# A change to a kernel

A Trainium2 kernel in raw Bass. Each change is traced through the code before it is run; then its result is given, and at the end why.

## The inputs

From the reference program:

~~~python
D_MODEL = 1024
BATCH = 1
SEQ = 512
DEPTH = 2
BLOCK = 128
A_WIDTH = D_MODEL // 2
A_HEAD_DIM = 64
A_HEADS = A_WIDTH // A_HEAD_DIM
A_KV_HEADS = A_HEADS // 4
WINDOW = 128
B_WIDTH = D_MODEL - A_WIDTH
SSM_GROUP = 16
SSM_GROUPS = B_WIDTH // SSM_GROUP
SSM_STATE = 64
DT_MIN = 0.001
DT_MAX = 0.1
C_WIDTH = D_MODEL
C_HEADS = A_HEADS
C_HEAD_DIM = C_WIDTH // C_HEADS
C_KV_HEADS = C_HEADS // 4
IDX_HEADS = 8
IDX_DIM = 64
TOPK_MAX = 256
NUM_BUCKETS = 32
REL_MAX_DIST = 1024
EPS = 1e-6
NEG_INF = -1e30
EVEN_SPLITS = (A_WIDTH, A_KV_HEADS * A_HEAD_DIM, A_KV_HEADS * A_HEAD_DIM, A_WIDTH, B_WIDTH, B_WIDTH)
ODD_SPLITS = (C_WIDTH, C_KV_HEADS * C_HEAD_DIM, C_KV_HEADS * C_HEAD_DIM, C_WIDTH,
              IDX_HEADS * IDX_DIM, IDX_DIM, IDX_HEADS)
N_EVEN = (DEPTH + 1) // 2
N_ODD = DEPTH // 2
HEAD_DIM = 64
N_HEADS_TOTAL = D_MODEL // HEAD_DIM
N_MEM_HEADS = 4
N_MIX_HEADS = N_HEADS_TOTAL - N_MEM_HEADS
D_MIX = N_MIX_HEADS * HEAD_DIM
MEM_TOKENS = 256
D_FF = 2816
def setup_inputs(seed=0):
    out = dict(first_inputs(seed))
    for name, value in second_inputs(seed + 1).items():
        if name != "x":
            out[name + "_2"] = value
    return out
def setup_inputs(seed=0):
    import zlib
    import numpy as np
    out = dict(_drawn_inputs(seed))
    spreads = {}
    factors = {'norm_g': 3.103,
     'ev_q_norm_g': 8.0,
     'ev_k_norm_g': 8.0,
     'ev_sinks': 4.864,
     'ev_ssm_log_dt': 3.827,
     'ev_ssm_a_re': 200.0,
     'ev_ssm_a_im': 3.757,
     'ev_ssm_b_re': 4.757,
     'ev_ssm_b_im': 4.728,
     'ev_ssm_c_re': 4.676,
     'ev_ssm_c_im': 4.864,
     'ev_glu_b': 8.0,
     'od_q_norm_g': 8.0,
     'od_k_norm_g': 8.0,
     'norm_mem_2': 4.65,
     'conv_b_2': 18.815,
     'norm_ffn_2': 3.645,
     'b_forget_2': 54.024}
    for name, (base, spread) in spreads.items():
        noise = np.random.default_rng([zlib.crc32(name.encode()), seed]).standard_normal(out[name].shape)
        drawn = base * np.exp(spread * noise) if base else spread * noise
        out[name] = __import__('jax').numpy.asarray(drawn.astype(out[name].dtype))
    for name, factor in factors.items():
        out[name] = (out[name] * factor).astype(out[name].dtype)
    return out
~~~

## The kernel

This version passes the check below. Parts that the changes do not touch are left out, as marked.

~~~python
import math
from contextlib import ExitStack
import numpy as np
import concourse.bass as bass
from concourse import mybir
F32 = mybir.dt.float32
F32R = mybir.dt.float32r
BF16 = mybir.dt.bfloat16
I32 = mybir.dt.int32
ALU = mybir.AluOpType
ACT = mybir.ActivationFunctionType
P = 128
S = 512
T = S // P
D = 1024
KD = D // P
# ... lines 17 to 20 left out
AH, AD, AKV = 8, 64, 2
CH, CD, CKV = 8, 128, 2
# ... lines 23 to 26 left out
FH, FD = 12, 64
# ... lines 28 to 42 left out
    def at(self, n):
        return self.base + n
# ... lines 45 to 49 left out
    def at(self, n):
        return self.base + n
class Weights:
# ... lines 53 to 78 left out
    def fetch(self, slot, buffer, kk, nn, pieces):
        self.arrived[buffer] += 16 * len(pieces) * (kk * nn // PIECE if buffer == THIRD else 1)
        self.raws.append((slot, buffer, kk, nn, pieces, self.free[buffer]))
        return self.arrived[buffer]
    def take_slot(self, kk, nn, r, need, lo_by_pool, hi_by_act):
        n = len(self.slots)
        self.slots.append((kk, nn, r, need))
        self.lo_by_pool.append(int(lo_by_pool))
        self.hi_by_pool.append(int(not hi_by_act))
# ... lines 88 to 261 left out
def block_kernel(nc, t, out):
    ctx = ExitStack()
    with ctx:
# ... lines 265 to 269 left out
        def wide(w, c0, width, kd=KD):
            first = len(W.slots)
            for c in range(c0, c0 + width, 256):
                n = min(256, c0 + width - c)
                W.add(kd, n, [(0, tiles(w, 0, kd)[:, :, c:c + n])])
            return first
# ... lines 276 to 283 left out
        AW, CW, FW = AH * AD, CH * CD, FH * FD
        u0 = AW + 256 + 512
        w_ev_u = [wide(ev, u0, 128), wide(ev, u0 + 128, 128), wide(ev, u0 + 256, 256)]
        w_ev_q = wide(ev, 0, AW)
        w_ev_k = len(W.slots)
        W.add(KD, 2 * AD, [(0, tiles(ev, 0, KD)[:, :, AW:AW + 2 * AD])])
        w_ev_ga = [wide(ev, AW + 256, 256), 0]
        w_ev_v = wide(ev, AW + 128, 128)
        w_ev_ga[1] = wide(ev, AW + 512, 256)
        w_ev_gb = [wide(ev, AW + 256 + 1024, 256), wide(ev, AW + 256 + 1280, 128), 0]
# ... lines 294 to 296 left out
        w_ev_gb[2] = wide(ev, AW + 256 + 1408, 128)
        w = deep(t["ev_w_out"][0], 0, KD)
        w_ev_out = [[w, w + 1], [w + 2, w + 3]]
        w_od_qi = [wide(od, 2 * CW + 512, 256), 0]
        w_od_ki = len(W.slots)
        ki0 = 2 * CW + 512 + IH * ID
        W.add(KD, ID + IH, [(0, tiles(od, 0, KD)[:, :, ki0:ki0 + ID + IH])])
        w_od_qi[1] = wide(od, 2 * CW + 512 + 256, 256)
        w_od_k = wide(od, CW, 256)
        w_od_q = wide(od, 0, CW)
        w_od_v = wide(od, CW + 256, 256)
        w_od_gate = wide(od, CW + 512, CW)
        def deep_half(w, half, k_first, k_tiles):
            first = len(W.slots)
            for k in range(k_first, k_first + k_tiles, 4):
                kk = min(4, k_first + k_tiles - k)
                W.add(kk, 512, [(0, tiles(w, k, kk)[:, :, half * 512:half * 512 + 512])])
            return first
        w_od_out = [deep_half(t["od_w_out"][0], 0, 0, KD), 0]
        w_mem_k, w_mem_v, w_q, w_k, w_v, w_qm, w_out = ([0, 0] for _ in range(7))
        PARTS = ((0, 6), (6, 8), (14, 8))
        w_up, w_down = {}, {}
        for layer in range(2):
            w_mem_k[layer] = wide(t["w_mem_kv_2"][layer], 0, 256)
            w_mem_v[layer] = wide(t["w_mem_kv_2"][layer], 256, 256)
        w_od_out[1] = deep_half(t["od_w_out"][0], 1, 0, KD)
        for layer in range(2):
            w_in = (fox, dil)[layer]
            w_q[layer], w_k[layer], w_v[layer] = [0] * 3, [0] * 3, [0] * 3
            w_q[layer][0] = wide(w_in, 0, 256)
# ... lines 327 to 334 stand in the diff
                w_v[layer][i] = wide(w_in, 2 * FW + 256 * i, 256)
            w_out[layer] = deep(t["w_out_2"][layer], 0, KD)
            for part, (u0, units) in enumerate(PARTS):
                w_up[layer, part] = len(W.slots)
                down = tiles(t["w_down_2"][layer], u0, units)
                quarters = {f"{odd + 1}{half + 1}": down[:, odd::2, half * 512:half * 512 + 512] for odd in range(2) for half in range(2)}
                up = tiles(t["w_up_2"][layer], 0, KD)
                for i in range(u0, u0 + units):
                    if i == u0 + units - 2:
                        arrived_12 = W.add_first_quarter(units // 2, quarters["12"])
                    W.add(KD, 256, [(0, up[:, :, i * P:(i + 1) * P]), (P, up[:, :, DFF + i * P:DFF + (i + 1) * P])], i >= SPLIT, part > 0 and i == u0)
                w_down[layer, part] = W.add_group(units // 2, quarters, arrived_12)
        h = sb("h", [P, T, D])
        h_at = nc.sbuf_base - T * D * 4
        x_hi = sb("x_hi", [P, KD, S], F32R)
        x_lo = sb("x_lo", [P, KD, S], F32R)
        col = sb("col", [P, C_COLS])
        ident = sb("ident", [P, P])
        head_sum = sb("head_sum", [P, 3])
        head_sel32, head_sel = sb("head_sel32", [LO + FH, FH]), sb("head_sel", [LO + FH, FH], F32R)
        eps_col = sb("eps_col", [P, 1])
        pih_col = sb("pih_col", [P, 1])
        neg_sink = sb("neg_sink", [P, AH])
        glu_half = sb("glu_half", [P, 16])
        seam_stat = sb("seam_stat", [P, 3, T])
        ps = ctx.enter_context(nc.psum_tensor("ps", [P, 8, 512], F32))
        bias_rows = nc.dram_tensor("bias_rows", [2, AH, BX], F32, kind="Internal")
        decay_rows = nc.dram_tensor("decay_rows", [FH, 7, P], F32, kind="Internal")
        dve_link, act_link = sig("dve_link"), sig("act_link")
# ... lines 364 to 424 left out
        class Seam:
            def __init__(self, out_, gain, banks, normed):
                self.out, self.gain, self.banks, self.normed = out_, gain, banks, normed
                self.rooted, self.inverted, self.scaled = tally("norm_rooted", T), tally("norm_inverted", T), tally("norm_scaled", T)
                self.turned, self.hi_ready, self.x_ready = tally("norm_turned", 8), tally("norm_hi", 8), tally("norm_x", 2 * KD)
# ... lines 430 to 433 left out
            def turn(self, pe, tile):
                pe.wait_ge(self.scaled.s, self.scaled.at(tile + 1))
                for k in range(KD):
                    mm = pe.transpose(self.bank(k)[:, (tile % 2) * P:(tile % 2) * P + P], self.normed[:, tile % 2, k * P:(k + 1) * P],
                                      ident[:, :])
                    if tile % 2 == 1 and k % 2 == 1:
                        mm.then_inc(self.turned.s, 1)
# ... lines 441 to 474 left out
            def scalar(self, act):
                link = linker(act, act_link)
                normed = self.normed
                def scaled(tile):
                    act.wait_ge(self.out.added.s, self.out.added.at(4 + tile + 1))
                    if tile >= 2:
                        act.wait_ge(self.turned.s, self.turned.at(4 if tile == 3 else 1))
# ... lines 482 to 487 left out
                def hi(half):
                    for k in range(4, KD):
                        act.wait_ge(self.turned.s, self.turned.at(4 * half + k // 2 + 1))
# ... lines 491 to 497 left out
            def vector(self, dve):
# ... lines 499 to 508 left out
                def high_low(k, half):
                    dve.wait_ge(self.turned.s, self.turned.at(4 * half + k // 2 + 1))
# ... lines 511 to 560 left out
        class Entry(Seam):
            def __init__(self, gain, banks, normed, arrived):
                self.gain, self.banks, self.normed = gain, banks, normed
                self.rooted, self.inverted, self.scaled = tally("norm_rooted", T), tally("norm_inverted", T), tally("norm_scaled", T - 1)
                self.turned, self.hi_ready, self.x_ready = tally("norm_turned", 8), tally("norm_hi", 2 * KD), tally("norm_x", 2 * KD)
                self.arrived, self.second_squared, self.second_scaled = arrived, sem("entry_squared"), sem("entry_scaled")
            def turn_two(self, pe, first):
# ... lines 568 to 570 left out
                for k in range(KD):
# ... lines 572 to 574 left out
                    if k % 2 == 1:
                        mm.then_inc(self.turned.s, 1)
# ... lines 577 to 601 left out
            def scalar(self, act, cols_in):
                link = linker(act, act_link)
                def squared(tile):
                    act.wait_ge(self.arrived[tile], 16)
                    if tile >= 2:
                        act.wait_ge(self.turned.s, self.turned.at(4))
# ... lines 608 to 615 left out
                def hi(half):
                    for k in range(KD):
                        act.wait_ge(self.turned.s, self.turned.at(4 * half + k // 2 + 1))
# ... lines 619 to 661 left out
        class EvenLayer:
# ... lines 663 to 665 left out
            def __init__(self):
# ... lines 667 to 678 left out
                self.inv, self.rows = place("a_inverse", 72, [P, T, LO + FH]), place("a_rows", 86, [LO + FH, S], F32R)
                self.pick = place("a_pick", 30, [LO + FH, FH, AD], F32R)
# ... lines 681 to 718 left out
                self.root_ready, self.inv_turned, self.inv_high, self.inv_split = (
                    tally("head_" + n, 1) for n in ("rooted", "turned", "high", "split"))
                self.inv_ready, self.spread = tally("head_inverted", 2), tally("head_spread", 6)
                self.scaled, self.turned, self.copied, self.summed, self.freed, self.glu_summed = (
                    sem("a_" + n) for n in ("scaled", "turned", "copied", "summed", "freed", "glu_summed"))
# ... lines 724 to 730 left out
                for i, (slot, j) in enumerate(((w_ev_u[0], 0), (w_ev_u[1], 0), (w_ev_u[2], 0), (w_ev_u[2], 1))):
                    b.append((slot, j, 4 + i))
# ... lines 733 to 746 left out
                for i, s in enumerate((-1, 1, 2, 3, 4, 5, 14, 14)):
                    self.gate_fill.setdefault(s, []).append((self.gate_first + i // 2, 4 * (i % 2)))
# ... lines 749 to 795 left out
            def tensor(self, pe):
# ... lines 797 to 875 left out
                def turn_inverse():
                    pe.wait_ge(self.inv_ready.s, self.inv_ready.at(2))
                    for tile in range(T):
                        mm = pe.transpose(ps[0:LO + FH, 6, tile * P:(tile + 1) * P], self.inv[:, tile, :], ident[:, :])
# ... lines 880 to 944 left out
            def attend(self, pe):
# ... lines 946 to 957 left out
                def turn(s):
# ... lines 959 to 969 left out
                    mm.then_inc(self.turned, 1)
# ... lines 971 to 1047 left out
            def scalar(self, act):
                link = linker(act, act_link)
                def evacuate(m, dst, func=ACT.Copy):
                    slot, j, bank = self.units[m]
                    if m < 4:
                        act.wait_ge(W.used, slot + 1)
                    elif self.ends(m):
                        act.wait_ge(W.used, slot + 1)
                    else:
                        act.wait_ge(self.block_done, self.told(m))
                    act.activation(dst, ps[:, bank, :], func).then_inc(self.evacuated, 1)
# ... lines 1059 to 1093 left out
                def evacuate_t(j):
                    evacuate(self.unit("t", j), self.bt[:, j // 2, j % 2, :])
                def evacuate_q(i):
                    evacuate(self.q_unit(i), self.q[:, i, :])
# ... lines 1098 to 1128 left out
                act.activation(self.pick[:, :, :], head_sel32[:, :].unsqueeze(2).to_broadcast([LO + FH, FH, AD]), ACT.Copy)
                evacuate(17, self.ga[0][:, :])
# ... lines 1131 to 1136 left out
                act.activation(self.rows[:, :], ps[0:LO + FH, 6, :], ACT.Copy).then_inc(self.inv_high.s, 1)
                spread_c(4)
                evacuate(18, self.ga[1][:, :])
                evacuate(19, self.tm[:, :, :, :].rearrange("p k d n -> p (k d n)"))
# ... lines 1141 to 1143 left out
                evacuate(20, self.vt)
                evacuate(21, self.ga[2][:, :])
# ... lines 1146 to 1148 left out
                evacuate(22, self.ga[3][:, :])
                act.wait_ge(self.y_made, 1)
                evacuate(23, self.v[:, :, :].rearrange("p t d -> p (t d)"))
# ... lines 1152 to 1159 left out
            def soft(self, act):
# ... lines 1161 to 1170 left out
                def copy(s):
# ... lines 1172 to 1176 left out
                    act.wait_ge(self.turned, s + 1)
# ... lines 1178 to 1233 left out
            def vector(self, dve):
# ... lines 1235 to 1394 left out
                dve.tensor_tensor(self.rows[LO:LO + FH, :], ps[LO:LO + FH, 6, :], self.rows[LO:LO + FH, :].bitcast(F32),
# ... lines 1396 to 1405 left out
            def weigh(self, dve):
                link = linker(dve, dve_link)
                def logits(s):
# ... lines 1409 to 1413 left out
                    for e in range(2):
                        hd, u = 2 * pair + e, (2 * s + e) % 4
                        if s >= 2:
                            dve.wait_ge(self.turned, s - 1)
# ... lines 1418 to 1505 left out
        def at(name, kb, shape, dt=F32):
            return at_a(name, 10 + kb, shape, dt)
        class OddLayer:
# ... lines 1509 to 1518 left out
            def __init__(self, seam, out_):
# ... lines 1520 to 1527 left out
                self.inv, self.rows = place("od_inverse", 48.25, [P, T, LO + FH]), place("od_rows", 70, [LO + FH, S], F32R)
# ... lines 1529 to 1538 left out
                self.root_ready, self.inv_turned, self.inv_high, self.inv_split = (
                    tally("head_" + n, 1) for n in ("rooted", "turned", "high", "split"))
                self.inv_ready, self.spread = tally("head_inverted", 2), tally("head_spread", 10)
                self.scored, self.logged, self.expd, self.scaled = (sem("o_" + n) for n in ("scored", "logged", "expd", "scaled"))
                self.turned, self.copied, self.summed, self.freed, self.made = (
                    sem("o_" + n) for n in ("turned", "copied", "summed", "freed", "made"))
# ... lines 1545 to 1548 left out
                for i, (slot, j) in enumerate(rest):
                    b.append((slot, j, i % 3))
                for i in range(3, 8):
                    b.append((w_od_gate + i // 2, i % 2, 3 if i % 2 else 7))
# ... lines 1553 to 1556 left out
                self.fill = {}
                n = 0
                for u in range(self.OUT[0]):
                    eighths = min(self.FILL[u % T], 4 * KD - n)
                    self.fill[u] = [(self.gate_unit + 4 + i // KD, i % KD) for i in range(n, n + eighths)]
                    n += eighths
                self.ready_at = {m: u for u, pieces in self.fill.items() for m, k in pieces if k == KD - 1}
# ... lines 1564 to 1583 left out
            def tensor(self, pe):
# ... lines 1585 to 1626 left out
                def turn_inverse():
                    pe.wait_ge(self.inv_ready.s, self.inv_ready.at(2))
                    for tile in range(T):
                        mm = pe.transpose(ps[0:LO + FH, 3, tile * P:(tile + 1) * P], self.inv[:, tile, :], ident[:, :])
                    mm.then_inc(self.inv_turned.s, 1)
                def spread(i):
# ... lines 1633 to 1637 left out
                    pe.matmul(ps[:, 4 + i % 4, :], head_sel[:, i:i + 1].to_broadcast([LO + FH, P]), self.rows[:, :],
# ... lines 1639 to 1671 left out
            def attend(self, pe):
# ... lines 1673 to 1685 left out
                def turn(u):
# ... lines 1687 to 1692 left out
                    mm.then_inc(self.turned, 1)
# ... lines 1694 to 1707 left out
                for u in range(n):
# ... lines 1709 to 1711 left out
                    for m, k in self.fill.get(u, ()):
# ... lines 1713 to 1735 left out
            def scalar(self, act):
# ... lines 1737 to 1743 left out
                def evacuate(m, dst, func=ACT.Copy):
                    act.activation(dst, done(m), func).then_inc(self.evacuated, 1)
# ... lines 1746 to 1761 left out
                for m in range(2):
                    evacuate(m, self.qi[:, m, :])
# ... lines 1764 to 1770 left out
                for n in range(24):
                    m = self.ki_unit + 1 + n // 2
                    if n % 2 == 1:
                        i = m - self.k_unit
                        evacuate(m, self.qi[:, m - 1, :] if i < 0 else self.qk[:, i, :])
# ... lines 1776 to 1779 left out
                evacuate(self.v_unit, self.v[:, 0:2, :].rearrange("p t d -> p (t d)"))
# ... lines 1781 to 1783 left out
                evacuate(self.v_unit + 1, self.v[:, 2:4, :].rearrange("p t d -> p (t d)"))
                for i in range(2):
                    evacuate(self.gate_unit + i, self.gate[:, i, :], ACT.Silu)
                act.wait_ge(self.inv_turned.s, self.inv_turned.at(1))
                act.activation(self.rows[:, :], ps[0:LO + FH, 3, :], ACT.Copy).then_inc(self.inv_high.s, 1)
                evacuate(self.gate_unit + 2, self.gate[:, 2, :], ACT.Silu)
# ... lines 1790 to 1792 left out
            def soft(self, act):
# ... lines 1794 to 1799 left out
                def copy(u):
# ... lines 1801 to 1803 left out
                    act.wait_ge(self.turned, u + 1)
# ... lines 1805 to 1819 left out
            def vector(self, dve):
# ... lines 1821 to 1856 left out
                dve.memset(self.inv[:, :, LO + 10:LO + FH], 0.0)
# ... lines 1858 to 1860 left out
                dve.tensor_tensor(self.rows[LO:LO + FH, :], ps[LO:LO + FH, 3, :], self.rows[LO:LO + FH, :].bitcast(F32),
# ... lines 1862 to 1868 left out
            def weigh(self, dve):
                link = linker(dve, dve_link)
                def logits(u):
                    hd, qb = self.steps[u]
                    w = (qb + 1) * P
                    if u >= 4:
                        dve.wait_ge(self.turned, u - 3)
# ... lines 1876 to 1939 left out
        class Memory:
            def __init__(self, X, Y, open_):
# ... lines 1942 to 1947 left out
                self.turned, self.hi_ready, self.ready = tally("norm_turned", 4), tally("norm_hi", 4), tally("norm_x", 2 * KD)
# ... lines 1949 to 1956 left out
            def scalar(self, act):
# ... lines 1958 to 1966 left out
                for k in range(4, KD):
                    act.wait_ge(self.turned.s, self.turned.at(k // 2 + 1))
# ... lines 1969 to 1977 left out
            def tensor(self, pe):
                pe.wait_ge(self.scaled.s, self.scaled.at(2))
                for k in range(KD):
                    for i in range(2):
                        mm = pe.transpose(self.bank(k)[:, i * P:(i + 1) * P], self.tiles[:, i, k * P:(k + 1) * P], ident[:, :])
                    if k % 2 == 1:
                        mm.then_inc(self.turned.s, 1)
# ... lines 1985 to 2000 left out
                            pe.wait_ge(self.open.added.s, self.open.added.at(j + 1))
                        else:
                            pe.wait_ge(self.evacuated, j + 1)
                        hi, lo = W.parts(slot)
                        for k in range(KD):
                            if j == 0:
                                pe.wait_ge(self.ready.s, self.ready.at(KD * l + k + 1))
                            x = [v[l][:, k, :] for v in (self.hi, self.lo)]
                            o = ps[:, self.X[j], 0:MT]
                            if j < 2:
                                mm = product(pe, o, [v[:, k, j * P:(j + 1) * P] for v in (hi, lo)], x, k == 0, k == KD - 1, False)
                            else:
                                mm = product(pe, o, [v[:, k, :] for v in (hi, lo)], [v[:, (j - 2) * P:(j - 1) * P] for v in x],
                                             k == 0, k == KD - 1, True)
                        mm.then_inc(self.block_done if j % 2 == 0 else W.used, 1)
            def inverses(self, dve):
                for i in range(2):
                    dve.wait_ge(self.rooted.s, self.rooted.at(i + 1))
                    dve.reciprocal(seam_stat[:, 2, i:i + 1], seam_stat[:, 1, i:i + 1]).then_inc(self.inverted.s, 1)
            def vector(self, dve):
                link = linker(dve, dve_link)
                for l in range(2):
                    for k in range(KD):
                        if l == 1 or k < 4:
                            dve.wait_ge(self.turned.s, self.turned.at(k // 2 + 1))
                            link(dve.tensor_scalar(self.hi[l][:, k, :], self.bank(k), self.gain(l, k), None, ALU.mult))
                        else:
                            dve.wait_ge(self.hi_ready.s, self.hi_ready.at(2 if k < 6 else 4))
# ... lines 2029 to 2040 stand in the diff
                self.v = at(name + "v", 24, [P, T, FH * FD])
                self.qm = at(name + "qm", 36, [P, 2, S])
                self.o_hi, self.o_lo = at(name + "o_hi", 0, [P, 6, S], F32R), at(name + "o_lo", 12, [P, 6, S], F32R)
                self.m_hi, self.m_lo = at(name + "m_hi", 36, [P, 2, S], F32R), at(name + "m_lo", 40, [P, 2, S], F32R)
                self.PT = at(name + "PT", 48, [P, 2, T, S])
                self.L = at(name + "L", 64, [P, 4, S])
                self.stat = soft_stat
                if layer == 0:
                    self.c32 = at("cum32", 44, [FH, S])
                    self.fz, self.fa = at("forget_logit", 74, [FH, S]), at("forget_soft", 76, [FH, S])
                    self.b_f = at("b_f", 78.5, [FH, 1])
                    self.decay = [at(f"decay{i}", kb, [P, 7 - i // 3, P]) for i, kb in enumerate((44, 72, 75.5, 79))]
                    self.first_block = [x[:, 6, :] for x in self.decay[0:3]] + [at("decay3_0", 47.5, [P, P])[:, :]]
                    self.tables_in, self.soft_ready, self.cum_ready = sem("forget_in"), sem("forget_soft"), sem("cum_ready")
                    self.decays_stored, self.decays_in = sem("decays_stored"), [sem(f"decays_in{i}") for i in range(2)]
                else:
                    self.tmp, self.mask = at("rope_tmp", 44, [P, 2, S]), at("dilated_mask", 72, [P, S])
                    self.cos, self.sin = at("rope_cos", 74, [P, S]), at("rope_sin", 76, [P, S])
                    self.tables_in, self.swapped, self.swap_free, self.roped = (sem(n) for n in ("rope_in", "swapped", "swap_free", "roped"))
                n = 2 * self.N
                self.scored, self.logged, self.expd, self.scaled = (tally("mix_" + x, n) for x in ("scored", "logits", "probs", "scaled"))
                self.turned, self.copied = tally("mix_turned", n), tally("mix_copied", n)
                self.summed, self.freed = tally("mix_values", 16), tally("mix_freed", 8)
                wq, wk, wv, wqm = w_q[layer], w_k[layer], w_v[layer], w_qm[layer]
                b = []
# ... lines 2066 to 2084 stand in the diff
                turned(wq[2], q_, 4)
                turned(wk[2], k_, 4)
                tokens(wv[2], 2)
                self.blocks = b
                self.evacuated = tally("mix_evacuated", len(b))
                last_of = [m == len(b) - 1 or b[m + 1][0] != b[m][0] for m in range(len(b))]
                self.ends = last_of
                self.told = [sum(not e for e in last_of[4:m + 1]) for m in range(len(b))]
                self.block_done = tally("mix_block", self.told[-1])
                self.made = {}
                for m, (slot, kind, j, _, _) in enumerate(b):
                    self.made[slot, j] = m
                self.fill = []
                for m in range(self.prelude, len(b)):
                    if b[m][1] == "tokens":
                        self.fill.append((m, 0, KD))
                    else:
                        self.fill += [(m, 0, KD // 2), (m, KD // 2, KD)]
                self.steps = [(i, p, qb) for i, p in enumerate(self.SEQ) for qb in range(T)]
                self.swaps, self.turned_by_act = {}, {}
                self.rope_tiles = []
                if layer == 1:
                    for i in range(2):
                        self.rope_tiles += [(q_, i, self.made[wq[0], i]), (k_, i, self.made[wk[0], i])]
                    for i in (1, 2):
                        for dst, w in ((q_, wq), (k_, wk)):
                            for j in range(2):
                                m = self.made[w[i], j]
                                step = [f[0] for f in self.fill].index(m) + 1
                                self.swaps[step] = len(self.rope_tiles)
                                self.turned_by_act[m] = len(self.rope_tiles)
                                self.rope_tiles.append((dst, 2 * i + j, m))
# ... lines 2117 to 2131 left out
            def head(self, p, e):
                r = slice(64 * e, 64 * e + 64)
                if isinstance(p, str):
                    j = int(p[1])
                    c = 128 * j + 64 * e
                    return self.qm[r, j, :], km[self.layer][r, j, :], lambda kb: vm[self.layer][:, kb, c:c + 64]
# ... lines 2138 to 2145 left out
            def dense(self, pe, m, k0, k1):
# ... lines 2147 to 2149 left out
                        pe.wait_ge(W.split_done, W.nth(slot))
                    before = [i for i in range(m) if self.blocks[i][3] == bank]
                    if before:
                        pe.wait_ge(self.evacuated.s, self.evacuated.at(before[-1] + 1))
                hi, lo = W.parts(slot)
                for k in range(k0, k1):
                    if kind == "tokens":
                        mm = product(pe, ps[:, bank, 0:256], [v[:, k, :] for v in (hi, lo)], [v[:, k, j * P:(j + 1) * P] for v in xs],
                                     k == 0, k == KD - 1, True)
                    else:
                        mm = product(pe, ps[:, bank, :], [v[:, k, j * P:(j + 1) * P] for v in (hi, lo)], [v[:, k, :] for v in xs],
                                     k == 0, k == KD - 1, False)
                if k1 == KD:
                    mm.then_inc(W.used if self.ends[m] else self.block_done.s, 1)
            def tensor(self, pe):
                layer, out_ = self.layer, self.out
                def scores(s):
                    i, p, qb = self.steps[s]
                    if self.column(p, qb):
                        return
                    if qb == 0:
                        if isinstance(p, str):
                            j = int(p[1])
                            pe.wait_ge(self.evacuated.s, self.evacuated.at(self.made[w_qm[layer], j] + 1))
                            pe.wait_ge(memory.evacuated, 4 * layer + 4)
                        elif layer == 0:
                            pe.wait_ge(self.evacuated.s, self.evacuated.at(self.made[w_k[layer][p // 2], p % 2] + 1))
                        else:
# ... lines 2178 to 2184 stand in the diff
                    for b in blocks:
                        c, w = self.column(p, b), self.keys(p, b) * P
                        for e in range(2):
                            q_, k_, _ = self.head(p, e)
                            pe.matmul(ps[:, e, c:c + w], q_[:, b * P:(b + 1) * P], k_[:, 0:w], start=b == qb, stop=True,
# ... lines 2190 to 2197 stand in the diff
                            pe.wait_ge(self.copied.s, self.copied.at(2 * (s - 1) + e + 1))
                        for i in range(self.keys(p, qb)):
                            mm = pe.transpose(ps[:, 2 + e, i * P:(i + 1) * P], self.L[:, (2 * s + e) % 4, i * P:(i + 1) * P], ident[:, :])
                        mm.then_inc(self.turned.s, 1)
                def values(i):
                    p = self.SEQ[i]
                    mem = isinstance(p, str)
                    if not mem:
                        pe.wait_ge(self.evacuated.s, self.evacuated.at(self.made[w_v[layer][p // 2], T - 1] + 1))
                    pe.wait_ge(self.copied.s, self.copied.at(2 * T * (i + 1)))
                    if i >= 1:
                        pe.wait_ge(self.freed.s, self.freed.at(i))
                    kt = 2 if mem else T
                    for kb in range(kt):
                        a = 0 if mem else kb * P
                        for e in range(2):
                            mm = pe.matmul(ps[64 * e:64 * e + 64, 4, a:S], self.head(p, e)[2](kb), self.PT[:, e, kb, a:S],
                                           start=kb == 0, stop=kb == kt - 1, skip_group_check=True)
                            if kb == kt - 1:
                                mm.then_inc(self.summed.s, 1)
                for m in range(4, self.prelude):
                    self.dense(pe, m, 0, KD)
                if layer == 0:
                    self.dense(pe, *self.fill[0])
                scores(0)
                if layer == 1:
                    self.dense(pe, *self.fill[0])
                for s in range(self.N):
                    if s + 1 < self.N:
                        scores(s + 1)
                    if s + 1 < len(self.fill):
                        self.dense(pe, *self.fill[s + 1])
# ... lines 2230 to 2256 left out
            def scalar(self, act):
# ... lines 2258 to 2265 left out
                def evacuate(m):
                    slot, kind, j, bank, dst = self.blocks[m]
                    if m < 4:
                        act.wait_ge(W.used, slot + 1)
                    elif self.ends[m]:
                        act.wait_ge(W.used, slot + 1)
                    else:
                        act.wait_ge(self.block_done.s, self.block_done.at(self.told[m]))
                    if kind == "forget":
                        act.wait_ge(self.tables_in, 16)
                        act.activation(self.fz[:, :], ps[0:FH, bank, :], ACT.Identity, bias=self.b_f[:, 0:1]).then_inc(self.evacuated.s, 1)
                        act.wait_ge(self.evacuated.s, self.evacuated.at(m + 1))
                        link(act.activation(self.fa[:, :], self.fz[:, :], ACT.Abs))
                        link(act.activation(self.fa[:, :], self.fa[:, :], ACT.Exp, scale=-1.0))
                        act.activation(self.fa[:, :], self.fa[:, :], ACT.Ln, bias=1.0).then_inc(self.soft_ready, 1)
                    else:
                        if m in self.turned_by_act:
                            swap(self.turned_by_act[m], ps[:, bank, :])
                        act.activation(dst, ps[:, bank, 0:dst.shape[1]], ACT.Copy).then_inc(self.evacuated.s, 1)
                def probs(s):
                    _, p, qb = self.steps[s]
                    w = self.keys(p, qb) * P
                    for e in range(2):
                        u = (2 * s + e) % 4
                        act.wait_ge(self.logged.s, self.logged.at(2 * s + e + 1))
                        act.activation(self.L[:, u, 0:w], self.L[:, u, 0:w], ACT.Exp, scale=-1.0, bias=self.stat[:, u, 0:1],
                                       accum_out=self.stat[:, u, 1:2]).then_inc(self.expd.s, 1)
                def copy(s):
                    i, p, qb = self.steps[s]
                    n = self.keys(p, qb)
                    if i >= 1 and qb == 0:
                        act.wait_ge(self.summed.s, self.summed.at(2 * i))
                    for e in range(2):
                        act.wait_ge(self.turned.s, self.turned.at(2 * s + e + 1))
                        act.activation(self.PT[:, e, 0:n, qb * P:(qb + 1) * P],
                                       ps[:, 2 + e, 0:n * P].rearrange("p (k q) -> p k q", q=P), ACT.Copy).then_inc(self.copied.s, 1)
                def store_decays():
                    act.wait_ge(self.cum_ready, 1)
                    for i0, n, k0 in ((0, 3, 0), (3, 2, 2), (5, 1, 1), (6, 1, 0)):
                        act.dma_start(decay_rows[:, i0:i0 + n, :], self.c32[:, k0 * P:(k0 + n) * P].rearrange("h (k x) -> h k x", x=P)).then_inc(
                            self.decays_stored, 16)
                def load_decays(p):
                    for hd in (2 * p, 2 * p + 1):
                        dst, row = self.decay[hd % 4], decay_rows[hd:hd + 1, :, :]
                        n = dst.shape[1]
                        act.dma_start(dst[:, :, :], row[:, 0:n, :].to_broadcast([P, n, P])).then_inc(self.decays_in[p % 2], 16)
                        if n == 6:
# ... lines 2313 to 2333 stand in the diff
                    copy(s)
            def vector(self, dve):
                link, layer = linker(dve, dve_link), self.layer
                def mask_decay(hd):
                    p, x = hd // 2, self.decay[hd % 4]
                    dve.wait_ge(self.decays_in[p % 2], self.pair_sent(p))
                    diagonal = causal[:, 3 * P:4 * P]
                    dve.tensor_tensor(self.first_block[hd % 4], self.first_block[hd % 4], diagonal, ALU.add)
                    dve.tensor_tensor(x[:, 5, :], x[:, 5, :], diagonal, ALU.add)
                    link(dve.tensor_tensor(x[:, 2:6:2, :], x[:, 2:6:2, :], diagonal.unsqueeze(1).to_broadcast([P, 2, P]), ALU.add))
                def by_decay(hd, qb):
                    x = self.decay[hd % 4]
                    if qb == 0:
                        return self.first_block[hd % 4], 1
                    if qb == 1:
                        return x[:, 0:6:5, :], 2
                    if qb == 2:
                        return x[:, 0:3, :].rearrange("p k n -> p (k n)"), 1
                    return x[:, 0:6, :].rearrange("p (a b) n -> p a (b n)", a=2)[:, :, 0:2 * P], 2
                def logits(s):
                    _, p, qb = self.steps[s]
                    w = self.keys(p, qb) * P
                    bias = causal[:, 0:w] if isinstance(p, str) else None if layer == 0 else by_x(self.mask, qb, w)
                    for e in range(2):
                        u, parts = (2 * s + e) % 4, 1
                        if layer == 0 and not isinstance(p, str):
                            bias, parts = by_decay(2 * p + e, qb)
                        by_part = lambda x: x if parts == 1 else x.rearrange("p (a x) -> p a x", a=parts)
                        if s >= 2:
                            dve.wait_ge(self.turned.s, self.turned.at(2 * (s - 2) + e + 1))
# ... lines 2364 to 2367 left out
                                                 op0=ALU.add, op1=ALU.min, accum_out=self.stat[:, u, 0:1]).then_inc(self.logged.s, 1)
                def scaled(s):
                    _, p, qb = self.steps[s]
                    w = self.keys(p, qb) * P
                    for e in range(2):
                        u = (2 * s + e) % 4
                        dve.wait_ge(self.expd.s, self.expd.at(2 * s + e + 1))
                        link(dve.reciprocal(self.stat[:, u, 2:3], self.stat[:, u, 1:2]))
                        dve.tensor_scalar(self.L[:, u, 0:w], self.L[:, u, 0:w], self.stat[:, u, 2:3], None, ALU.mult).then_inc(self.scaled.s, 1)
                def finish(i):
                    p = self.SEQ[i]
                    dve.wait_ge(self.summed.s, self.summed.at(2 * (i + 1)))
                    hi, lo = self.out.operand(6 + int(p[1]) if isinstance(p, str) else p)
                    link(dve.tensor_copy(hi, ps[:, 4, :]))
                    dve.tensor_tensor(lo, ps[:, 4, :], hi.bitcast(F32), ALU.subtract).then_inc(self.freed.s, 1)
                def rope(i):
                    dst, tile, m = self.rope_tiles[i]
                    x, tmp = dst[:, tile, :], self.tmp[:, i % 2, :]
                    dve.wait_ge(self.swapped, i + 1)
                    dve.wait_ge(self.evacuated.s, self.evacuated.at(m + 1))
                    dve.tensor_tensor(tmp, ps[:, 5, :], self.sin[:, :], ALU.mult).then_inc(self.swap_free, 1)
                    link(dve.tensor_tensor(x, x, self.cos[:, :], ALU.mult))
                    dve.wait_ge(self.swap_free, i + 1)
                    dve.tensor_tensor(x, x, tmp, ALU.add).then_inc(self.roped, 1)
                if layer == 0:
                    fz, fa, c32 = self.fz, self.fa, self.c32
                    dve.wait_ge(self.soft_ready, 1)
                    link(dve.scalar_tensor_tensor(fz[:, :], fz[:, :], 0.0, fa[:, :], ALU.min, ALU.subtract))
                    link(dve.memset(fa[:, :], 1.0))
# ... lines 2397 to 2404 stand in the diff
                    for i in range(4):
                        rope(i)
                logits(0)
                for s in range(self.N):
                    scaled(s)
                    if s + 1 < self.N:
                        logits(s + 1)
                    if layer == 0 and s in self.MASKS:
                        mask_decay(self.MASKS[s])
                    if s in self.swaps:
                        rope(self.swaps[s])
                    if s % T == 1 and s > T:
                        finish(s // T - 1)
                finish(7)
                for tile in range(T):
                    self.out.add(dve, 0, tile)
        class Down:
            OPERAND = {"1": 0, "2": 1, "4": 2, "5": 3, "6": 4, "7": 5, "3": 6}
            TARGET = {"X1": (0, 0), "Z": (0, 0), "Y5": (1, 1), "X6": (0, 1), "X7": (1, 0), "X7b": (1, 1), "Y3": (0, 1), "W": (1, 0)}
            READS = ("X1", "X1", "Y5", "Y5", "Z", "X6", "Z", "X6", "X7", "X7b", "Y3", "X7", "X7b", "Y3", "W", "W")
            class Added:
                LAST = (("Z", 0), ("Z", 1), ("X7b", 0), ("X7b", 1), ("Y3", 0), ("Y3", 1), ("W", 0), ("W", 1))
                def __init__(self, down):
                    self.s, self.down = down.read.s, down
                def at(self, n):
                    return self.down.taken(*self.LAST[n - 1])
            def __init__(self, group, a_hi, a_lo, pairs, n, first_ready, pair_ready, freed, u0, j0):
                self.group, self.a, self.n, self.u0, self.j0 = group, (a_hi, a_lo), n, u0, j0
                self.bank = {c: 2 * pairs[(n - 4 + i) % 4] for i, c in enumerate("XYZW")}
# ... lines 2434 to 2526 left out
        class ConvFFN:
            PAIRS = ((1, 2, 0, 3), (1, 0, 2, 3), (2, 1, 0, 3))
            def __init__(self, layer):
# ... lines 2530 to 2532 left out
                for part, (_, n) in enumerate(PARTS):
                    kb = 7 * n // 2
                    self.a.append([at(f"{name}a{part}_{x}", i * kb, [P, n // 2, 7, 2 * P], F32R) for i, x in enumerate(("hi", "lo"))])
# ... lines 2536 to 2772 left out
        memory = Memory((3, 7, 0, 1), (2, 4, 5, 6), od_out)
        mixers, ffns = [], []
        for layer in range(2):
            mixers.append(Mixer(layer))
            ffns.append(ConvFFN(layer))
# ... lines 2778 to 2781 left out
        with stage() as b:
            @b.sync
            def _(sp):
# ... lines 2785 to 2789 left out
                sp.wait_ge(odd.turned, len(odd.steps))
# ... lines 2791 to 2848 left out
def constants():
# ... lines 2850 to 2870 left out
    sel_twice = np.zeros((LO + FH, FH), f)
    sel_twice[0:FH] = sel_twice[LO:LO + FH] = np.eye(FH, dtype=f)
# ... lines 2873 to 2905 left out
~~~

## The check

Each version is built for the chip and then run in the instruction-level simulator with its race detector on. The run must end, and the outputs must be finite and agree with the reference within bounds. A version can fail by a data race, a semaphore race, a deadlock, NaN or inf, wrong values, a read of memory that it has not written, or a refusal by the build. The simulator fills memory that was never written with NaN and refuses most reads of bytes that still belong to an earlier tile.

## Change 1, to the kernel above

~~~diff
--- before.py
+++ after.py
@@ -327,8 +327,11 @@
             w_k[layer][0] = wide(w_in, FW, 256)
             if layer == 0:
                 w_forget = wide(w_in, 3 * FW, P)
+            if layer == 0:
+                w_qm[layer] = wide(w_in, 3 * FW + FH, 256)
             w_v[layer][0] = wide(w_in, 2 * FW, 256)
-            w_qm[layer] = wide(w_in, 3 * FW + (FH if layer == 0 else 0), 256)
+            if layer == 1:
+                w_qm[layer] = wide(w_in, 3 * FW, 256)
             for i in range(1, 3):
                 w_q[layer][i] = wide(w_in, 256 * i, 256)
                 w_k[layer][i] = wide(w_in, FW + 256 * i, 256)
@@ -2029,12 +2032,12 @@
                         dve.scalar_tensor_tensor(self.lo[l][:, k, :], self.bank(k), self.gain(l, k), self.hi[l][:, k, :].bitcast(F32),
                                                  ALU.mult, ALU.subtract).then_inc(self.ready.s, 1)
         class Mixer:
-            SEQ = (0, 1, "m0", "m1", 2, 3, 4, 5)
+            SEQS = (("m0", "m1", 0, 1, 2, 3, 4, 5), (0, 1, "m0", "m1", 2, 3, 4, 5))
             N = 8 * T
-            LOADS = {3: 2, 7: 3, 19: 4, 23: 5}
-            MASKS = {1: 2, 2: 3, 13: 4, 14: 5, 17: 6, 18: 7, 21: 8, 22: 9, 25: 10, 26: 11}
+            LOADS = {3: 0, 4: 1, 11: 2, 15: 3, 19: 4, 23: 5}
+            MASKS = {5: 0, 6: 1, 9: 2, 10: 3, 13: 4, 14: 5, 17: 6, 18: 7, 21: 8, 22: 9, 25: 10, 26: 11}
             def __init__(self, layer):
-                self.layer = layer
+                self.layer, self.SEQ = layer, self.SEQS[layer]
                 name = f"mix{layer}_"
                 q_, k_ = (at(name + n, kb, [P, 6, S]) for n, kb in (("q", 0), ("k", 12)))
                 self.q, self.k = q_, k_
@@ -2066,19 +2069,22 @@
                 for slot, dst, bank in ((wq[0], q_, 4), (wk[0], k_, 6)):
                     for j in range(2):
                         b.append((slot, "turned", j, bank + j, dst[:, j, :]))
-                if layer == 0:
-                    b.append((w_forget, "forget", 0, 0, None))
-                for tile in range(T):
-                    b.append((wv[0], "tokens", tile, 1 + tile, self.v[:, tile, 0:256]))
-                self.prelude = len(b)
-                self.first_v = self.prelude - T
                 def turned(slot, dst, j0):
                     for j in range(2):
                         b.append((slot, "turned", j, 6 + j, dst[:, j0 + j, :]))
                 def tokens(slot, i):
                     for tile in range(T):
                         b.append((slot, "tokens", tile, 6 + tile % 2, self.v[:, tile, 256 * i:256 * i + 256]))
-                turned(wqm, self.qm, 0)
+                if layer == 0:
+                    b.append((w_forget, "forget", 0, 0, None))
+                    turned(wqm, self.qm, 0)
+                    self.prelude = len(b)
+                    tokens(wv[0], 0)
+                else:
+                    for tile in range(T):
+                        b.append((wv[0], "tokens", tile, 1 + tile, self.v[:, tile, 0:256]))
+                    self.prelude = len(b)
+                    turned(wqm, self.qm, 0)
                 turned(wq[1], q_, 2)
                 turned(wk[1], k_, 2)
                 tokens(wv[1], 1)
@@ -2178,7 +2184,7 @@
                             place = [(id(d), tile) for d, tile, _ in self.rope_tiles].index((id(self.k), p))
                             pe.wait_ge(self.roped, place + 1)
                     if s == 0:
-                        pe.wait_ge(self.evacuated.s, self.evacuated.at(self.first_v + 1))
+                        pe.wait_ge(self.evacuated.s, self.evacuated.at(5))
                     else:
                         pe.wait_ge(self.logged.s, self.logged.at(2 * s))
                     blocks = (qb, qb + 1) if qb < T - 1 and self.column(p, qb + 1) else (qb,)
@@ -2190,8 +2196,8 @@
                                       skip_group_check=True).then_inc(self.scored.s, 1)
                 def turn(s):
                     _, p, qb = self.steps[s]
-                    if s == 0:
-                        pe.wait_ge(self.evacuated.s, self.evacuated.at(self.first_v + 3))
+                    if s == 0 and layer == 1:
+                        pe.wait_ge(self.evacuated.s, self.evacuated.at(self.prelude - 1))
                     for e in range(2):
                         pe.wait_ge(self.scaled.s, self.scaled.at(2 * s + e + 1))
                         if s >= 1:
@@ -2313,21 +2319,21 @@
                             act.dma_start(self.first_block[hd % 4], row[:, 6, :].to_broadcast([P, P])).then_inc(self.decays_in[p % 2], 16)
                 for m in range(self.prelude):
                     evacuate(m)
-                    if self.layer == 0 and m == self.first_v:
-                        store_decays()
-                    if self.layer == 0 and m == self.first_v + 1:
-                        act.wait_ge(self.decays_stored, 64)
-                        load_decays(0)
-                        load_decays(1)
                     if self.layer == 1 and 1 <= m < 5:
                         dst, tile, made = self.rope_tiles[m - 1]
                         act.wait_ge(self.evacuated.s, self.evacuated.at(max(made, 1) + 1))
                         swap(m - 1, dst[:, tile, :])
+                if self.fill[0][2] == KD:
+                    evacuate(self.fill[0][0])
                 probs(0)
                 for s in range(self.N):
                     if s + 1 < self.N:
                         probs(s + 1)
+                        if self.layer == 0 and s == 0:
+                            store_decays()
                         if self.layer == 0 and s + 1 in self.LOADS:
+                            if s + 1 == 3:
+                                act.wait_ge(self.decays_stored, 64)
                             load_decays(self.LOADS[s + 1])
                     if s + 1 < len(self.fill) and self.fill[s + 1][2] == KD:
                         evacuate(self.fill[s + 1][0])
@@ -2397,8 +2403,6 @@
                     link(dve.tensor_tensor_scan(c32[:, :], fa[:, :], fz[:, :], 0.0, ALU.mult, ALU.add))
                     dve.tensor_scalar(c32[:, :], c32[:, :], -FD ** 0.5, None, ALU.mult).then_inc(self.cum_ready, 1)
                     dve.wait_ge(causal_in, 16)
-                    mask_decay(0)
-                    mask_decay(1)
                 else:
                     dve.wait_ge(self.tables_in, 48)
                     dve.wait_ge(causal_in, 32)
~~~

### Trace

**Step 1, inventory.**
- Weights: for layer 0 the `w_qm` slot moves ahead of `w_v[0]`; layer 1 keeps its order.
- `SEQS`: layer 0 runs m0, m1, 0..5; layer 1 is as before. `LOADS` and `MASKS` now cover heads 0..3.
- Blocks: layer 0's prelude is q, k, forget, qm (banks 4-7, 0, 6, 7), and the first values move into the fill on banks 6/7.
- Waits: `scores(0)` waits on evacuation 5; `turn(0)` waits only in layer 1.
- ACT: `evacuate(self.fill[0][0])` is new; `store_decays` moves to s=0 and pairs 0 and 1 load at s+1=3 and 4.
- DVE: `mask_decay(0)` and `mask_decay(1)` leave the start.

**Step 2, weight order against use.** Layer 0 slots are q0, k0, forget, qm, v0, q1 and so on. Blocks are m=0,1 q; 2,3 k; 4 forget; 5,6 qm; 7..10 v0; then q1. Both orders agree, so `act.wait_ge(W.used, slot + 1)` counts the right slot. The swapped slots are both `KD` by 256, so their bytes are equal. `told` is 0 at m=4, 1 at m=5, and 2, 3, 4 at m=7, 8, 9. PE increments `block_done` on exactly these non-ending blocks. Layer 1 has prelude 8, so `at(self.prelude - 1)` is 7, the old `first_v + 3`, and `at(5)` is the old `first_v + 1`. Counts hold.

**Step 3, banks 6 and 7.** Does m=5 overwrite k's unread result? `before` gives m=2, so PE waits for evacuation 3. m=6 waits for 4, m=7 (bank 6) for 6, m=8 (bank 7) for 7, m=9 for 8. Each wait names the last reader of that bank.

**Step 4, banks 0 to 3 at the start.** `scores(0)` writes banks 0 and 1. Bank 0 held forget (m=4), and `at(5)` covers its evacuation. Bank 1 no longer holds a value tile. The old code wrote banks 1 to 3 for m=5.. with no predecessor in `before`, so what orders them against the norm? Blocks 0..3 sit in banks 4..7, and eight transposed 256-column pieces need four banks, which leaves 0..3. Blocks 0..3 consume every k of x, each announced only after the reads of its bank, and PE starts and completes matmuls in program order. The seam's own lines are partly unseen, but on this reading turn(0), on banks 2 and 3, needs no wait in layer 0. Bank 4 for `values(0)` follows `copied.at(8)`, and ACT copies come after evacuation 1.

**Step 5, the new ACT evacuation.** Can `evacuate(7)` before `probs(0)` hang? Layer 0 has `self.dense(pe, *self.fill[0])` before `scores(0)`. That dense needs evacuation 6, which ACT gives in the prelude. So m=7 completes without DVE. In layer 1 `fill[0]` is (8, 0, 4); 4 is not `KD`, so nothing is evacuated. At s=0 ACT takes m=8 from `fill[1]`, at s=2 m=10. All 28 fill entries run once.

**Step 6, memory heads first.** `scores(0)` waits for evacuation 6 (m=5, qm tile 0) and `memory.evacuated` at 4. `scores(4)` waits for 7. The causal bias is guarded by `dve.wait_ge(causal_in, 16)`, still before `logits(0)`. The body of `column` is left out; it takes `p` and `qb`, not the position. `values(0)` reads `PT` blocks 0 and 1, which four copies with n=2 filled. For pair 0, kb=3 reads only columns 384.., written at qb=3.

**Step 7, later keys and values.** Pair 0 starts at s=8 and needs evacuation 3; its values need evacuation 11, done at ACT s=2. Pair 2 starts at s=16; k1's first tile ends at fill 9. Pair 4 starts at s=24; k2's first tile ends at fill 21, its second at 23. v2 ends at fill 27, PE step 26, ahead of pair 4's last copies. No cycle appears.

**Step 8, decay storage.** `c32` occupies 44..46, `decay0` 44..47.5. Does the load overwrite the rows before the store has read them? `store_decays` issues four DMAs of 16, and at s+1=3 ACT waits for 64 before `load_decays(0)`. The Trainium skill's DMA page says that only the full increment means the data has landed; 64 is the full sum of four. `decay1` at 72..75.5 and `decay2` at 75.5..79 cover `fz` (74..76), `fa` (76..78) and `b_f` (78.5). The scan ends before `cum_ready`, which ACT waited for; the bias read ended at evacuation 5. ACT's wait for `cum_ready` at s=0 cannot hang, because DVE signals it before `logits(0)`.

**Step 9, load and mask schedule.** Heads 0, 1: loaded at 3, masked at 5, 6, first read by `logits(8)`, issued at DVE s=7. Heads 2, 3: loaded at 4, masked at 9, 10, read by `logits(12)` at s=11. Pair 2 reuses buffers 0, 1: its load follows `probs(11)`, which waited for pair 0's last logits. Pair 3 follows `probs(15)`, pair 4 `probs(19)`, pair 5 `probs(23)`. Masks 13/14, 17/18, 21/22, 25/26 lie between load and use. On `decays_in[0]`, pair 2's increments begin after DVE passed pair 0's waits at s=5, 6, so they cannot satisfy those early. Pairs 0 and 1 use different semaphores. The body of `pair_sent` is unseen; load order within each parity is unchanged.

**Step 10, result buffers.** `finish(0)` at s=5 writes `m_hi[0]` at 36..38 over `qm[0]`. Its matmuls for steps 0..3 precede `summed`, so the overwrite is ordered. `finish(1)` at s=9 treats `qm[1]` alike. `finish(2)` writes over q and k tile 0 at s=13, after steps 8..11. The output projection's waits are left out. If it assumes the old finishing order and starts early, it could read an operand too soon; if it comes after `values(7)`, which waits for `freed.at(7)`, only pair 5 is outstanding. This stays unproven.

**Step 11, weighing.** No printed line yields a fault. The riskiest new access is the load over `c32` in `decay0`, closed by `act.wait_ge(self.decays_stored, 64)`. The remaining doubt lies in the unseen output projection and seam lines. The forecast is that the version passes.

Verdict before the run: it passes the check (chance of passing: 82 in 100).

### Result

The version passed the check. It also gave the right result on a Trainium2 chip.

## Why change 1 passed

A near version read memory that it had not written, or went out of bounds:

~~~text
RuntimeError: Attempt to read data for sbuf tensor mix0_v_142 (id: 119) accessed memory that's potentially conflicting with
  - m_lo1_139 (line 1508, 
~~~

From that version to this one:

~~~diff
--- before.py
+++ after.py
@@ -2324,4 +2324,6 @@
                         act.wait_ge(self.evacuated.s, self.evacuated.at(max(made, 1) + 1))
                         swap(m - 1, dst[:, tile, :])
+                if self.fill[0][2] == KD:
+                    evacuate(self.fill[0][0])
                 probs(0)
                 for s in range(self.N):
~~~

Change 1 moves layer 0's first value block out of the prelude, which becomes 7 blocks, so `self.fill[0]` is `(7, 0, KD)`, a whole block. PE computes it before `scores(0)`. The ACT loop `evacuate(self.fill[s + 1][0])` starts at `fill[1]`, block 8, and the prelude loop stops at block 6. Only `if self.fill[0][2] == KD: evacuate(self.fill[0][0])` copies block 7 from bank 6 into `self.v[:, 0, 0:256]`.

The near version lacks just these two lines. No other printed line writes those columns, yet `values` reads them at kb=0 for pairs 0 and 1. The message says that a read of `mix0_v` met bytes still belonging to `m_lo1`; that it is this slice is likely, as the message gives no index. The count hides the gap: block 8's evacuation supplies the eighth increment, so the wait meant for block 7 passes without its copy, and every later count then arrives one block late.

In layer 1 `fill[0]` is a half block `(8, 0, 4)`, in layer 0's old order it was `(9, 0, 4)`, and `fill[1]` finishes it, so a loop from `fill[1]` missed nothing. There the new condition is false.

The rule comes from the code (every block needs one evacuation) and the message. The full version also gave the right result on the chip. The near version on a chip: not run. By the counts a hang would be expected: layer 0 has 27 blocks, `values` for pair 4 waits for evacuation 27, and only 26 would be made.

The trace in hindsight. The forecast was right. Step 5 decided it: it put block 7's copy before `probs(0)`, found block 8 at s=0 and block 10 at s=2, and counted all 28 fill entries once. That coverage is what the near version breaks, but the step asked mainly about a hang, and step 11 ranked the load over `c32` as the riskiest access instead. Step 4 rested on unseen seam lines, step 6 on the unseen body of `column`, step 9 on unseen `pair_sent`, and step 10 on the unseen output projection. The pass settles for the simulator that none of these failed; the right result on the chip agrees.

To carry over. When blocks move from a prelude into a software-pipelined fill list, check that the consumer's loop, if it starts at entry 1, still handles entry 0 once that entry is a whole block. A counting semaphore does not show which block was skipped.
